# A change to a kernel

A Trainium2 kernel in Tile. Each change is traced through the code before it is run; then its result is given, and at the end why.

## The inputs

From the reference program:

~~~python
D_MODEL = 1024
BATCH = 1
SEQ = 2048
DEPTH = 1
D_MIX = D_MODEL
GLA_HEADS = 4
GLA_DV = (D_MIX // 2) // GLA_HEADS
GLA_DK = GLA_DV // 2
GLA_LOWRANK = 16
GLA_TAU = 16.0
GLA_CHUNK = 16
ATT_HEADS = 8
ATT_HD = (D_MIX - GLA_HEADS * GLA_DV) // ATT_HEADS
DILATIONS = ((128, 1), (512, 4), (2048, 16))
ATT_BLOCK = 128
N_GROUPS = 4
EXPERTS_PER_GROUP = 8
N_EXPERTS = N_GROUPS * EXPERTS_PER_GROUP
TOP_K = 2
D_FF_EXPERT = 512
MOE_BLOCK = 128
EPS = 1e-6
GLA_QK = GLA_HEADS * GLA_DK
GLA_V = GLA_HEADS * GLA_DV
ATT_W = ATT_HEADS * ATT_HD
IN_SIZES = (GLA_QK, GLA_QK, GLA_V, GLA_V, GLA_LOWRANK, ATT_W, ATT_W, ATT_W)
IN_SPLITS = tuple(sum(IN_SIZES[:i + 1]) for i in range(len(IN_SIZES) - 1))
IN_COLS = sum(IN_SIZES)
kernel_name = 'hymba_gla_dilated_hmoe'
_drawn_inputs = setup_inputs
def setup_inputs(seed: int = 0) -> dict:
    key = jax.random.key(seed)
    ks = jax.random.split(key, 17)
    nrm = jax.random.normal
    f = jnp.float32
    return {
        'x': nrm(ks[0], (BATCH, SEQ, D_MODEL), f),
        'norm1_g': 1.0 + 0.02 * nrm(ks[1], (DEPTH, D_MODEL), f),
        'w_in': nrm(ks[2], (DEPTH, D_MODEL, IN_COLS), f) * D_MODEL ** -0.5,
        'gla_gate_w2': nrm(ks[3], (DEPTH, GLA_LOWRANK, GLA_QK), f) * GLA_LOWRANK ** -0.5,
        'gla_gate_b': 0.1 * nrm(ks[4], (DEPTH, GLA_QK), f),
        'gla_norm_g': 1.0 + 0.02 * nrm(ks[5], (DEPTH, GLA_DV), f),
        'w_out': nrm(ks[6], (DEPTH, D_MIX, D_MODEL), f) * D_MIX ** -0.5,
        'norm2_g': 1.0 + 0.02 * nrm(ks[7], (DEPTH, D_MODEL), f),
        'router_group_w': nrm(ks[8], (DEPTH, D_MODEL, N_GROUPS), f) * D_MODEL ** -0.5,
        'router_group_b': 0.01 * nrm(ks[9], (DEPTH, N_GROUPS), f),
        'router_expert_w': nrm(ks[10], (DEPTH, D_MODEL, N_EXPERTS), f) * D_MODEL ** -0.5,
        'router_expert_b': 0.01 * nrm(ks[11], (DEPTH, N_EXPERTS), f),
        'expert_w1': nrm(ks[12], (DEPTH, N_EXPERTS, D_MODEL, D_FF_EXPERT), f) * D_MODEL ** -0.5,
        'expert_w3': nrm(ks[13], (DEPTH, N_EXPERTS, D_MODEL, D_FF_EXPERT), f) * D_MODEL ** -0.5,
        'expert_w2': nrm(ks[14], (DEPTH, N_EXPERTS, D_FF_EXPERT, D_MODEL), f) * D_FF_EXPERT ** -0.5,
        'final_norm_g': 1.0 + 0.02 * nrm(ks[15], (D_MODEL,), f),
    }
def setup_inputs(seed=0):
    import zlib
    import numpy as np
    out = dict(_drawn_inputs(seed))
    spreads = {}
    factors = {'gla_norm_g': 2.705,
     'router_group_b': 15.344,
     'router_expert_b': 3.781,
     'final_norm_g': 8.177,
     'norm2_g': 2.737}
    for name, (base, spread) in spreads.items():
        noise = np.random.default_rng([zlib.crc32(name.encode()), seed]).standard_normal(out[name].shape)
        drawn = base * np.exp(spread * noise) if base else spread * noise
        out[name] = jnp.asarray(drawn.astype(out[name].dtype))
    for name, factor in factors.items():
        out[name] = (out[name] * factor).astype(out[name].dtype)
    return out
~~~

## The kernel

This version passes the check below. Parts that the changes do not touch are left out, as marked.

~~~python
from contextlib import ExitStack
from functools import partial
from itertools import chain
import concourse.bass as bass
import concourse.tile as tile
from concourse import mybir
F32 = mybir.dt.float32
F32R = mybir.dt.float32r
BF = mybir.dt.bfloat16
I32 = mybir.dt.int32
AF = mybir.ActivationFunctionType
OP = mybir.AluOpType
AX = mybir.AxisListType
PSUM = bass.MemoryType.PSUM
T = 2048
D = 1024
KD = D // 128
NT = T // 128
EPS = 1e-6
SLOTS = 160
SHARES = (2.2, 1.4, 0.8)
# ... lines 22 to 27 stand in the diff
    for w in main:
        if w is None:
            units -= 1
            if units == 0:
                return
            continue
        owed += w * share
        while owed > 0:
            got = next(fill, 0)
            if got == 0:
                return
            owed -= got or 0
def drain(*steps):
    for _ in chain(*steps):
        pass
class Layer:
    def __init__(self, tc, a, scratch):
        self.tc, self.nc, self.a = tc, tc.nc, a
        s = scratch
        self.gqT = s("gqT", (256, T))
        self.gkT = s("gkT", (256, T))
        self.aqs, self.akh, self.akl = (s(n, (1024, T)) for n in ("aqs", "akh", "akl"))
        self.gv = s("gv", (T, 512))
        self.gs = s("gs", (T, 512))
        self.av = s("av", (4, T, 128))
        self.la_d = s("la_d", (T, 256))
        self.hp = s("hp", (T, D))
        self.og = s("og", (T, 512))
        self.stat = s("stat", (4, 192, 128))
        self.fac = s("fac", (4, 3, 2 * T))
        self.oT = s("oT", (512, T))
        self.n2 = s("n2", (T + 128, D))
        self.acc = s("acc", (T + 129, D))
        self.table = s("table", (NE * STRIDE, 2), I32)
        self.ovl = s("ovl", (128, 2), I32)
        self.perm = s("perm", (T, 1), I32)
        self.entries, self.loads = [], []
        self.last = None
    def pool(self, st, name, bufs, **k):
        return st.enter_context(self.tc.tile_pool(name=name, bufs=bufs, reuse_waits="tile", **k))
    def consts(self, pool):
        nc = self.nc
        self.ident = pool.tile([128, 128], F32, name="ident")
        nc.sync.dma_start(self.ident, self.a["c_ident"])
        self.mhalf = pool.tile([128, 1], F32, name="mhalf")
        nc.gpsimd.memset(self.mhalf, -0.5)
        self.warm = pool.tile([128, 1], F32, name="warm")
        nc.scalar.activation(self.warm, self.mhalf, AF.Square)
        self.ovn = pool.tile([1, 2], I32, name="ovn")
        self.over = pool.tile([1, 1], F32, name="over")
        self.late = pool.tile([128, NT], F32, name="late")
        self.pos = pool.tile([128, NT], I32, name="pos")
        self.tok = pool.tile([128, NT], I32, name="tok")
        self.cpool = pool
    def late_consts(self):
        nc, pool = self.nc, self.cpool
        for k, shape in (("tri16", (128, 128)), ("gmask", (128, 5, 64)), ("kcol", (128, 2))):
            t = pool.tile(list(shape), F32, name=k)
            nc.sync.dma_start(t if len(shape) == 2 else t.rearrange("p a b -> p (a b)"), self.a["c_" + k])
            setattr(self, k, t)
        self.kcol, self.gcol = self.kcol[:, 0:1], self.kcol[:, 1:2]
    def blanks(self):
        nc = self.nc
        zero = self.cpool.tile([128, 64], F32, name="zero")
        nc.gpsimd.memset(zero, 0.0)
        sts = [nc.gpsimd.dma_start(self.table.rearrange("(p r) c -> p (r c)", p=128), self.a["c_table"].rearrange("(p r) c -> p (r c)", p=128))]
        for t in (self.n2, self.acc):
            sts.append(nc.gpsimd.dma_start(t[T:T + 128, :].rearrange("p (a c) -> p a c", c=64), zero.unsqueeze(1).broadcast_to((128, D // 64, 64))))
        sts.append(nc.gpsimd.dma_start(self.acc[T + 128].rearrange("(p c) -> p c", c=64), zero[0:D // 64]))
        for st in sts:
            self.behind(st, self.powed, "the first tiles come first")
    def behind(self, later, earlier, reason):
        self.tc.add_manual_dep(later.ins, earlier.ins.name, mybir.DependencyInfo(mybir.DependencyClass.NoSync, mybir.DependencyReason.SCHED_ONLY), reason=reason)
    def rstd(self, out, ss, scale, eps):
        nc = self.nc
        nc.vector.tensor_scalar(out, ss, scale, eps, OP.mult, OP.add)
        self.powed = nc.gpsimd.tensor_tensor(out, out, self.mhalf.broadcast_to(out.shape) if out.shape[1] != 1 else self.mhalf, OP.pow)
    def front(self):
        tc, nc, a = self.tc, self.nc, self.a
        with ExitStack() as st:
            pool = partial(self.pool, st)
            keep = pool("a_keep", 1)
            np_ = pool("a_n", 2)
            xp = pool("a_x", 3)
            wp = pool("a_w", 2)
            sp = pool("a_st", 3)
            mps = pool("a_mps", 3, space=PSUM)
            ps1 = self.ps1 = self.pool(self.glast, "g_ps1", 3, space=PSUM, side="right")
            g1 = keep.tile([128, D], F32, name="g1")
            nc.scalar.dma_start(g1, a["norm1_g"].broadcast_to((128, D)))
            nh, nl = {}, {}
            def norm_tile(i):
# ... lines 120 to 123 left out
                x = xp.tile([128, D], F32, name="x")
# ... lines 125 to 127 left out
                self.rstd(ss, ss, 1.0 / D, EPS)
                nc.vector.scalar_tensor_tensor(x, x, ss, g1, op0=OP.mult, op1=OP.mult)
                for u in range(2):
# ... lines 131 to 135 left out
                    nc.vector.tensor_tensor(l, tp, h.bitcast(F32), OP.subtract)
                    yield 0.45
            def split_w(c0, n, hi, lo):
                src = a["w_in"][0].rearrange("(k p) c -> p k c", p=128)
                for u in range(2):
# ... lines 141 to 144 left out
                    nc.vector.tensor_tensor(lo[:, ks], raw, hi[:, ks].bitcast(F32), OP.subtract)
# ... lines 146 to 150 left out
            def dmajor(w, q, dst, row0):
                hi, lo = w
                for m in range(2):
# ... lines 154 to 162 left out
                    if dst in ("aq", "ak"):
# ... lines 164 to 169 left out
                        nc.vector.tensor_tensor(v(ol), p, v(oh).bitcast(F32), OP.subtract)
# ... lines 171 to 211 left out
            def lowrank(q):
# ... lines 213 to 224 left out
                for t2 in range(2):
# ... lines 226 to 235 left out
                    nc.vector.scalar_tensor_tensor(u, u, 0.0, e, op0=OP.min, op1=OP.subtract)
# ... lines 237 to 255 left out
            def att_cols(h, after):
# ... lines 257 to 266 left out
                for n, q in enumerate(qs):
                    yield from dmajor(wq, q, "aq", 256)
                    yield from dmajor(wk, q, "ak", 256)
                    if after:
# ... lines 271 to 281 left out
            first = gla_cols(0)
            weave(first, chain(*(norm_tile(i) for i in range(4, 8))), 0.4)
            self.blanks()
            drain(first)
# ... lines 286 to 293 left out
    def gla(self, st):
# ... lines 295 to 302 left out
        ac = keep.tile([128, 2, 4, 64], F32, name="acc")
# ... lines 304 to 315 left out
            V = io.tile([128, 2, 512], F32, name="V")
# ... lines 317 to 320 left out
        def unit(n, lt, ql, kl, V, gs):
            nc.vector.tensor_scalar(lt, lt, -640.0, None, OP.max)
            gp = ps1.tile([128, 4, 128], F32, name="t")
            for p in range(2):
                for c in range(2):
                    nc.tensor.matmul(gp[:, 2 * p + c, :], lt[:, c, p * 128:(p + 1) * 128], self.tri16, start=True, stop=True, skip_group_check=True)
            G = ew.tile([128, 512], F32, name="G", bufs=1)
            nc.scalar.copy(G, gp.rearrange("p c t -> p (c t)"))
            Gc = G.rearrange("p (c t) -> p c t", t=128)
            yield 1.5
            d = ew.tile([128, 512], F32, name="d")
            nc.vector.tensor_tensor(d.rearrange("p (c t) -> p c t", t=128), Gc[:, :, 127:128].broadcast_to((128, 4, 128)), Gc, OP.subtract)
            nc.scalar.activation(d, d, AF.Exp)
            e = ew.tile([128, 512], F32, name="f")
            nc.scalar.activation(e, G, AF.Exp)
# ... lines 336 to 343 left out
            def products(s, kx, qx):
                if s % 2 == 0:
                    box.append(lps.tile([128, 2, 2, 4, 64], F32, name="lev"))
# ... lines 347 to 358 left out
                if s < 5:
                    m = self.gmask[:, s, :].bitcast(I32).unsqueeze(1).unsqueeze(1).broadcast_to((128, 2, 4, 64))
# ... lines 361 to 363 left out
            Gb = G.rearrange("p (m l) -> p m l", l=4)
            b = ew.tile([128, 512], F32, name="d")
            nc.vector.tensor_tensor(b.rearrange("p (m l) -> p m l", l=4), Gb, Gb[:, :, 1:2].broadcast_to((128, 128, 4)), OP.subtract)
# ... lines 367 to 372 left out
            last = (kh, b)
# ... lines 374 to 379 left out
            for s, l in enumerate((4, 8, 16, 32, 64)):
                f = ew.tile([128, 512], F32, name="f")
                two = lambda t: t.rearrange("p (m two l) -> p m two l", two=2, l=l)
                fv, gv, qv, kv = two(f), two(G), two(ql), two(kl)
                ref = gv[:, :, 0, l - 1:l].broadcast_to((128, 256 // l, l))
                nc.vector.tensor_tensor(fv[:, :, 0, :], ref, gv[:, :, 0, :], OP.subtract)
                nc.vector.tensor_tensor(fv[:, :, 1, :], gv[:, :, 1, :], ref, OP.subtract)
                nc.scalar.activation(f, f, AF.Exp)
                X = ew.tile([128, 512], F32, name="X", bufs=3)
                Xv = two(X)
                products(s, *last)
                nc.vector.tensor_tensor(Xv[:, :, 0, :], kv[:, :, 0, :], fv[:, :, 0, :], OP.mult)
                nc.vector.tensor_tensor(Xv[:, :, 1, :], qv[:, :, 1, :], fv[:, :, 1, :], OP.mult)
                last = (X, X)
                yield 3.0
            products(5, *last)
# ... lines 396 to 398 left out
            for c in range(2):
# ... lines 400 to 409 left out
                if i < NT - 1:
# ... lines 411 to 437 left out
        for n in range(8):
            cur = nxt
            u = unit(n, *cur)
            for s, w in enumerate(u):
# ... lines 442 to 447 left out
    def att(self, gla, left):
# ... lines 449 to 454 left out
        KH, KL, QS = (keep.tile([128, 2, T], F32, name=x) for x in ("kh", "kl", "qs"))
        out = self.out_gla(opools, fps)
        next(out)
        V, OU, stat = {}, {}, {}
# ... lines 459 to 484 left out
        def qcols(br, blk):
# ... lines 486 to 490 left out
            return slice(blk, T, 16)
        def score(p, br, blk):
            if (br, blk) == (0, 0):
                stat[p] = pools["on"].tile([128, 3, 2, 2, 16], F32, name="st", bufs=2)
# ... lines 495 to 517 left out
        def weigh(p, br, blk, kbs, PT):
            g, b4 = divmod(blk, 4)
            if blk == 0:
                OU[p, br] = pools["on"].tile([128, T], F32, name=f"o{br}", bufs=2)
            if b4 == 0:
                po[0] = pools["ops"].tile([128, 4, 128], F32, name="po")
            for x, kb in enumerate(kbs):
                for h in range(2):
                    hs = slice(64 * h, 64 * h + 64)
                    self.last = nc.tensor.matmul(po[0][hs, b4, :], (V[p, br, 0][:, kb, hs] if br else V[p, kb // 8][:, kb % 8, hs]), PT[:, h, x, :], start=b4 == 0 and x == 0,
# ... lines 528 to 554 left out
        def shares(p):
# ... lines 556 to 563 left out
            for b in range(3):
                nc.vector.tensor_tensor(as_(f[lo, b], b), as_(mn[lo], b), tok(nd[lo], b), OP.subtract)
# ... lines 566 to 575 left out
        def combine(p, n, eng):
            c = slice(n * 512, (n + 1) * 512)
            fb = pools["sm"].tile([128, 3, 512], F32, name="fb", bufs=2)
            for h in range(2):
                nc.sync.dma_start(fb[64 * h:64 * h + 64], self.fac[p][:, h * T + n * 512:h * T + n * 512 + 512].unsqueeze(0).broadcast_to((64, 3, 512)))
# ... lines 581 to 585 left out
        def steps():
            units = [(p, br, blk) for p in range(4) for br, half in ((0, 0), (2, 0), (1, 0), (0, 1))
                     for blk in (range(16) if br else range(8 * half, 8 * half + 8))]
            late = {}
# ... lines 590 to 593 left out
            for i in range(N + 3):
                u = units[i] if i < N else None
                if u:
                    p, br, blk = u
                    one.append(score(*u))
                    if p < 3:
                        for v in {(1, 3): [(2,)], (0, 11): [(0, 0)], (0, 12): [(1,)]}.get((br, blk), ()):
                            load_v(p + 1, *v)
                        for c in {(1, 15): ((0, 512), (512, 896)), (0, 11): ((896, 1408),), (0, 15): ((1408, T),)}.get((br, blk), ()):
# ... lines 603 to 605 left out
                    if (br, blk) == (0, 15) and p < 3:
                        sh = shares(p)
                        late[i + 2] = lambda p=p: sums(p)
                        for t in (16, 17, 19):
                            late[i + t] = lambda sh=sh: next(sh, None)
                        for n in range(4):
                            late[i + 24 + 2 * n] = lambda p=p, n=n: combine(p, n, nc.gpsimd)
                if one and (len(one) > 2 or not u):
                    two.append(turn(*one.pop(0)))
                if two and (len(two) > 1 or not u):
                    weigh(*two.pop(0))
                if i in late:
                    late.pop(i)()
# ... lines 619 to 631 left out
        def tail():
            parts = iter(range(0, T, 512))
            for n, w in enumerate(gla):
# ... lines 635 to 646 left out
        for n, bufs in (("on", 1), ("sm", 1)):
            pools[n] = self.pool(right, "t_" + n, bufs, side="right")
        for n, bufs in (("masks", 1), ("v", 1), ("wk", 3)):
# ... lines 650 to 657 left out
    def out_gla(self, pools, fps):
# ... lines 659 to 662 left out
        def placed(k, ins):
            if k == 0 and self.last:
                self.behind(ins, self.last, "kept for where attention leaves the tensor engine idle")
# ... lines 666 to 669 left out
        def turn(og):
# ... lines 671 to 676 left out
            nc.vector.tensor_tensor(ol, t, oh.bitcast(F32), OP.subtract)
            return oh, ol
        cur, og = turn(load(0)), load(1)
        yield 0.45
        for i in range(NT):
            rows = slice(i * 128, (i + 1) * 128)
            oh, ol = cur
            xs = []
            for f in range(2):
                xs.append(io.tile([128, 512], F32, name="xr", bufs=4))
                nc.sync.dma_start(xs[f], a["x"][0, rows, f * 512:(f + 1) * 512])
            for f in range(2):
# ... lines 689 to 699 left out
                if f == 0 and i + 1 < NT:
                    cur, og = turn(og), load(i + 2) if i + 2 < NT else None
                    yield 0.45
            yield None
    def split_wout(self, keep, half, raws):
        nc = self.nc
        hi = keep.tile([128, 4, D], F32R, name="woh")
        lo = keep.tile([128, 4, D], F32R, name="wol")
        for n in range(8):
# ... lines 709 to 712 left out
            nc.vector.tensor_tensor(lo[:, k, c], raw, hi[:, k, c].bitcast(F32), OP.subtract)
        return hi, lo
    def mid(self, st):
# ... lines 716 to 725 left out
        g2 = keep.tile([128, D], F32, name="g2")
        nc.sync.dma_start(g2, a["norm2_g"].broadcast_to((128, D)))
# ... lines 728 to 734 left out
        rc = keep.tile([128, SLOTS + 32 + 16 + 32], F32, name="rc")
# ... lines 736 to 743 left out
        nc.vector.tensor_copy(tokm, rc[:, SLOTS + 48:].rearrange("p (t c) -> p t c", c=2))
        islot = keep.tile([128, SLOTS], BF, name="islot")
        nc.vector.tensor_copy(islot, rc[:, 0:SLOTS])
        nc.vector.tensor_copy(self.tok, rc[:, SLOTS + 32:SLOTS + 48])
        consts = rc[:, 0:32], islot, rc[:, SLOTS:SLOTS + 32], rc[:, SLOTS + 32:SLOTS + 48], tokm, tri, one
        def load(i):
# ... lines 750 to 752 left out
            h = io.tile([128, D], F32, name="h")
            self.loads.append(nc.sync.dma_start(h, self.hp[rows, :]))
            return ot, h
        def split(ot, h):
# ... lines 757 to 759 left out
            nc.vector.tensor_tensor(ol, ot, oh.bitcast(F32), OP.subtract)
            return oh, ol, h
        def project(i, between, oh, ol, h):
            rows = slice(i * 128, (i + 1) * 128)
            ss = wk.tile([128, 2], F32, name="ss")
            n2 = wk.tile([128, D], F32, name="n2")
            for f in range(2):
# ... lines 767 to 774 left out
                if f == 0:
                    between()
                    nc.vector.tensor_scalar(ss[:, 0:1], ss[:, 0:1], 1.0 / D, EPS, OP.mult, OP.add)
            nc.sync.dma_start(self.acc[rows, :], h)
            nc.vector.scalar_tensor_tensor(ss[:, 1:2], ss[:, 1:2], 1.0 / D, ss[:, 0:1], op0=OP.mult, op1=OP.add)
# ... lines 780 to 794 left out
        def logits(i, n):
            j, u0 = divmod(i, 2)
            b, at = divmod(i, 4)
            if at == 0:
                lg[b] = rt.tile([128, 4, NR], F32, name="lg")
# ... lines 800 to 819 left out
        raw = load(0)
        cur, raw = split(*raw), load(1)
        n2 = None
        def rank(i):
            nonlocal cum, ids
            for _ in range(4):
                if scatters and i < NT:
                    scatters.pop(0)()
            j, late = divmod(i - 3, 2)
            if i == NT:
                logits(i - 2, 1)
            if i >= 3 and late == 0 and j < NT // 2:
                logits(*((2 * j, 2) if i < NT else (2 * j + 1, 1)))
                if j % 2:
                    cum, ids, more = self.route(rt, sps, lg[j // 2], 2 * j - 2, 4, cum, ids, *consts)
                    scatters.extend(more)
        for i in range(NT + 2):
            yield
            if i == 2:
                rt = self.pool(st, "m_rt", 2, side="right")
            if i < NT:
                nxt, raw = (split(*raw) if i + 1 < NT else None), (load(i + 2) if i + 2 < NT else None)
                prev, n2 = n2, project(i, partial(rank, i), *cur)
                cur = nxt
# ... lines 844 to 848 left out
        self.behind(nc.scalar.activation(self.warm, self.mhalf, AF.Silu), self.exped, "the experts' function comes in before they start")
        G = [self.e_in.tile([128, D], F32, name="G", bufs=2) for _ in range(2)]
        R = self.e_in.tile([64, D], F32, name="R")
        self.first = {e: (G[e], R[32 * e:32 * e + 32], 32 * e) for e in range(2)}
        idx = rt.tile([128, 3], I32, name="idx", bufs=1)
        for p, c in ((128, slice(0, 2)), (64, slice(2, 3))):
            v = ids[0:p, 2 * c.start:2 * c.stop].rearrange("p (u c) -> p u c", c=2)
            nc.vector.scalar_tensor_tensor(idx[0:p, c], v[:, :, 0], float(T), v[:, :, 1], op0=OP.add, op1=OP.add)
        for t, x in ((R, idx[0:64, 2:3]), (G[0], idx[:, 0:1]), (G[1], idx[:, 1:2])):
            g = nc.gpsimd.indirect_dma_start(out=t, out_offset=None, in_=self.n2, in_offset=bass.IndirectOffsetOnAxis(ap=x, axis=0))
        for f in scatters:
            self.behind(f(), g, "the first experts' tokens come before the table")
        self.overflow(rt, sps, cum, one)
    def route(self, rt, sps, lg, t0, B, cum, ids, iota, islot, ebase, tokid, tokm, tri, one):
        nc = self.nc
        BIG = 1.0e30
        V = nc.vector
        tl = lambda n, *s, dt=F32: rt.tile([128, *s], dt, name=f"{n}{B}", bufs=1)
# ... lines 867 to 869 left out
        def first_max(x, n, name):
# ... lines 871 to 873 left out
            V.tensor_tensor(oh, x, bc(m, n), OP.is_equal)
# ... lines 875 to 877 left out
            V.tensor_tensor(oh, oh, bc(f, n), OP.is_equal)
# ... lines 879 to 882 left out
        V.tensor_tensor(ge, g, bc(gm, 4), OP.subtract)
        nc.scalar.activation(ge, ge, AF.Exp)
        gp = tl("gp", B)
        V.tensor_reduce(gp, ge, AX.X, OP.add)
        V.reciprocal(gp, gp)
# ... lines 888 to 897 left out
        V.tensor_tensor(d, v2, v1, OP.subtract)
# ... lines 899 to 902 left out
        V.tensor_tensor(gate[:, :, 0], p1, gp, OP.mult)
# ... lines 904 to 906 left out
        cums = rt.tile([128, B, 32], BF, name="cum", bufs=2)
# ... lines 908 to 921 left out
        for b in range(B):
            for e in range(2):
                oh = rt.tile([128, SLOTS], BF, name="oh", bufs=4)
                V.tensor_scalar(oh, islot, x[:, b, e:e + 1], None, OP.is_equal)
                for o, c, t in ((128, 0, pr[:, 128 + 2 * e:130 + 2 * e]), (32, 128, pr[32 * e:32 * e + 32, 132:134])):
                    nc.tensor.matmul(t, oh[:, c:c + o], tokm[:, t0 + b], start=False, stop=b == B - 1, skip_group_check=True)
        now = rt.tile([128, 6], F32, name="ids", bufs=2)
# ... lines 929 to 935 left out
        V.tensor_tensor(R, pb, ebase.unsqueeze(1).broadcast_to((128, B, 32)), OP.add)
        sl = tl("sl", 2, B)
        si = rt.tile([128, 2, B], I32, name=f"si{B}", bufs=2)
        for k, M in enumerate((M1, M2)):
            V.tensor_tensor(M, M, R, OP.mult)
            V.tensor_reduce(sl[:, k], M, AX.X, OP.add)
        V.tensor_copy(si, sl)
        ent = rt.tile([128, B, 2, 2], I32, name=f"ent{B}", bufs=2)
        for b in range(B):
            V.tensor_copy(ent[:, b, :, 0], tokid[:, t0 + b:t0 + b + 1].broadcast_to((128, 2)))
        V.tensor_copy(ent[:, :, :, 1].bitcast(F32), gate)
        V.tensor_copy(self.late[:, t0:t0 + B], goh[:, :, 3])
        def scatter(b, k):
            st = nc.gpsimd.indirect_dma_start(out=self.table, out_offset=bass.IndirectOffsetOnAxis(ap=si[:, k, b:b + 1], axis=0),
                                              in_=ent[:, b, k, :], in_offset=None)
            for other in self.entries:
                self.tc.declare_no_dep(st.ins, other.ins, reason="every entry has a row of its own")
            self.entries.append(st)
            return st
        return cum, now, [partial(scatter, b, k) for b in range(B) for k in range(2)]
    def overflow(self, rt, sps, cum, one):
        nc = self.nc
        V = nc.vector
        pc = sps.tile([128, 32], F32, name="sm")
        nc.tensor.matmul(pc, one, cum, start=True, stop=True)
        x = rt.tile([128, 32], F32, name="ox")
        V.tensor_scalar(x, pc, float(127 - SLOTS), 0.0, OP.add, OP.max)
        xi = rt.tile([128, 32], I32, name="oxi")
        V.tensor_copy(xi, x)
        V.tensor_scalar(xi, xi, 7, None, OP.arith_shift_right)
        V.tensor_copy(x, xi)
        end = rt.tile([128, 32], F32, name="oe")
        z = rt.tile([128, 32], F32, name="oz")
        V.memset(z, 0.0)
        V.tensor_tensor_scan(end, x, z, 0.0, OP.add, OP.add)
        k = self.kcol
        V.tensor_scalar(z, end, k, None, OP.is_le)
        e = rt.tile([128, 2], F32, name="oeb")
        V.tensor_reduce(e[:, 0:1], z, AX.X, OP.add)
        V.tensor_tensor(z, z, x, OP.mult)
        V.tensor_reduce(e[:, 1:2], z, AX.X, OP.add)
        V.tensor_tensor(e[:, 1:2], k, e[:, 1:2], OP.subtract)
        V.tensor_scalar(e[:, 1:2], e[:, 1:2], 128.0, float(SLOTS), OP.mult, OP.add)
        V.scalar_tensor_tensor(e[:, 1:2], e[:, 0:1], float(STRIDE), e[:, 1:2], op0=OP.mult, op1=OP.add)
        ei = rt.tile([128, 2], I32, name="oei")
        V.tensor_copy(ei, e)
        nc.sync.dma_start(self.ovl, ei)
        V.tensor_copy(self.ovn[:, 0:1], end[0:1, 31:32])
        V.tensor_copy(self.over, end[0:1, 31:32])
    def order(self, wk, sps):
        nc = self.nc
        V = nc.vector
        late, tok = self.late, wk.tile([128, NT], F32, name="pk", bufs=1)
        V.tensor_copy(tok, self.tok)
        tri, one = (wk.tile([128, 128], F32, name="p" + n, bufs=1) for n in "to")
        nc.sync.dma_start(tri, self.a["c_stri"])
        V.memset(one, 1.0)
        ps = sps.tile([128, 2, NT], F32, name="r")
        nc.tensor.matmul(ps[:, 0], tri, late, start=True, stop=False, skip_group_check=True)
        nc.tensor.matmul(ps[:, 1], one, late, start=False, stop=True, skip_group_check=True)
        before, end, pos, x = (wk.tile([128, NT], F32, name="p" + n, bufs=1) for n in "bepx")
        V.memset(x, 0.0)
        V.tensor_tensor_scan(end, ps[:, 1], x, 0.0, OP.add, OP.add)
        V.tensor_tensor(before, end, ps[:, 1], OP.subtract)
        V.tensor_tensor(before, before, ps[:, 0], OP.add)
        V.tensor_scalar(x, tok, -1.0, float(T - 1), OP.mult, OP.add)
        V.tensor_tensor(x, x, late, OP.mult)
        V.tensor_tensor(x, x, tok, OP.add)
        V.tensor_tensor(pos, x, before, OP.subtract)
        V.tensor_copy(self.pos, pos)
        V.tensor_scalar(self.pos, self.pos, 7, None, OP.arith_shift_right)
        V.tensor_copy(x, self.pos)
        V.tensor_scalar(pos, pos, 16.0, None, OP.mult)
        V.scalar_tensor_tensor(pos, x, float(1 - T), pos, op0=OP.mult, op1=OP.add)
        V.tensor_copy(self.pos, pos)
        V.tensor_scalar(tok, tok, end[:, NT - 1:NT], float(T), OP.add, OP.is_lt)
        again = self.over
        V.tensor_scalar(end[0:1, 0:1], end[0:1, NT - 1:NT], float(T - 128 * NB), None, OP.is_gt)
        V.tensor_tensor(again, again, end[0:1, 0:1], OP.add)
        V.tensor_scalar(again, again, 0.0, float(NB), OP.is_gt, OP.mult)
        V.tensor_copy(self.ovn[:, 1:2], again)
        return tok
    def moe_raw(self):
        self.moest = ExitStack()
        self.rp = self.pool(self.moest, "e_raw", 6, side="right")
        self.firstst = ExitStack()
        self.e_in = self.pool(self.firstst, "e_in", 1, side="right")
    def moe(self):
        tc, nc, a = self.tc, self.nc, self.a
        with self.moest as st:
            pool = partial(self.pool, st)
            rp = self.rp
            keep = pool("e_keep", 1)
            fg = keep.tile([128, D], F32, name="fg")
            wp = pool("e_w", 5)
            gp = pool("e_g", 2)
            mm = pool("e_mm", 4, space=PSUM)
            tps = pool("e_tps", 1, space=PSUM)
            rps = pool("e_rps", 2, space=PSUM)
            acc4 = self.acc.rearrange("t (g c) -> (t g) c", g=4)
            table = self.table.rearrange("(e r) c -> r e c", e=NE)
            itA = keep.tile([128, NE, 2], I32, name="it")
            irA = keep.tile([128, NE, 2], I32, name="ir")
            i4A = keep.tile([128, NE], I32, name="i4")
            def entries(es):
                ld = [nc.sync.dma_start(itA[:, es], table[0:128, es])]
                for g in range(4):
                    ld.append(nc.sync.dma_start(irA[32 * g:32 * g + 32, es], table[128:160, es]))
                for l in ld:
                    for st in self.entries:
                        tc.add_manual_dep(l.ins, st.ins.name, mybir.DependencyInfo(mybir.DependencyClass.Sync, mybir.DependencyReason.DATA),
                                          reason="the whole table is read")
                f4 = gp.tile([128, NE], F32, name="f4", bufs=1)
                nc.vector.tensor_copy(f4[:, es], irA[:, es, 0])
                nc.vector.tensor_scalar(f4[:, es], f4[:, es], 4.0, self.gcol, OP.mult, OP.add)
                nc.vector.tensor_copy(i4A[:, es], f4[:, es])
            places = keep.tile([128, NT], I32, name="places")
            soon = keep.tile([128, NT], I32, name="soon")
            def order():
                nc.sync.dma_start(fg, a["final_norm_g"].unsqueeze(0).broadcast_to((128, D)))
                free = self.order(gp, rps)
                sts = []
                for b in range(NT):
                    st = nc.gpsimd.indirect_dma_start(out=self.perm, out_offset=bass.IndirectOffsetOnAxis(ap=self.pos[:, b:b + 1], axis=0),
                                                      in_=self.tok[:, b:b + 1], in_offset=None)
                    for other in sts:
                        tc.declare_no_dep(st.ins, other.ins, reason="every token has a row of its own")
                    sts.append(st)
                l = nc.sync.dma_start(places, self.perm.rearrange("(p j) c -> p (j c)", p=128))
                for st in sts:
                    tc.add_manual_dep(l.ins, st.ins.name, mybir.DependencyInfo(mybir.DependencyClass.Sync, mybir.DependencyReason.DATA),
                                      reason="the whole table is read")
                x = gp.tile([128, NT], F32, name="pf", bufs=1)
# ... lines 1069 to 1075 stand in the diff
                if j < NB:
# ... lines 1077 to 1082 stand in the diff
                for n, (_, x) in enumerate(some):
                    junk = gp.tile([128, D], BF, name="junk", bufs=1)
# ... lines 1085 to 1091 stand in the diff
                    g = nc.gpsimd.indirect_dma_start(out=a["out"][0], out_offset=bass.IndirectOffsetOnAxis(ap=at, axis=0), in_=x, in_offset=None)
                    if isinstance(j, int):
                        for other in gives:
                            tc.declare_no_dep(g.ins, other.ins, reason="every token is in one block")
                        gives.append(g)
            def pairs(js):
                out = []
                for n in range(0, len(js), 2):
                    raw = rp.tile([128, 2, D], F32, name="raw")
                    out.append([take(j, raw[:, u]) for u, j in enumerate(js[n:n + 2])])
                return out
            def added(st, e):
                if e is not None and e >= 24:
                    for other in takes:
                        tc.declare_no_dep(st.ins, other.ins, reason="no tokens of the last group")
                    adds.append(st)
            def weights(e, after={}):
                parts = []
                for name, kk, n in (("expert_w1", 8, 512), ("expert_w3", 8, 512), ("expert_w2", 4, 1024)):
                    w = a[name][0, e] if isinstance(e, int) else a[name][0, bass.ds(e, 1)].rearrange("o k n -> (o k) n")
                    w = w.rearrange("(k p) n -> p k n", p=128)
                    for half in range(2):
                        ks = slice(half * kk // 2, (half + 1) * kk // 2)
                        parts.append((w[:, ks, :], kk // 2, n))
                out = []
                for part, (src, kk, n) in enumerate(parts[i] for i in (0, 2, 1, 3, 4, 5)):
                    raw = rp.tile([128, kk, n], F32, name="raw")
                    ld = nc.sync.dma_start(raw, src)
                    if isinstance(e, int) and e == 0:
                        self.behind(ld, self.loads[3 + 2 * part], "the loads of the tiles before the experts come first")
                    hi = wp.tile([128, kk, n], F32R, name="hi")
                    lo = wp.tile([128, kk, n], F32R, name="lo")
                    split = nc.scalar.copy(hi, raw), nc.vector.tensor_tensor(lo, raw, hi.bitcast(F32), OP.subtract)
                    if part in after:
                        for later, earlier in after[part]:
                            self.behind(split[later], earlier, "what the tensor engine waits for comes first")
                    out.append((raw, hi, lo))
                w1a, w3a, w1b, w3b, w2a, w2b = out
                return (w1a, w1b), (w3a, w3b), (w2a, w2b)
            def gather(e):
                G = gp.tile([128, D], F32, name="G", bufs=3)
                nc.gpsimd.indirect_dma_start(out=G, out_offset=None, in_=self.n2,
                                             in_offset=bass.IndirectOffsetOnAxis(ap=itA[:, e, 0:1], axis=0))
                R = gp.tile([32, D], F32, name="R")
                nc.gpsimd.indirect_dma_start(out=R, out_offset=None, in_=self.n2,
                                             in_offset=bass.IndirectOffsetOnAxis(ap=irA[0:32, e, 0:1], axis=0))
                return G, R
            def turn(G, R, at=0):
                tp = tps.tile([128, KD, 128], F32, name="tp")
                for k in range(KD):
                    nc.tensor.transpose(tp[:, k, :], G[:, k * 128:(k + 1) * 128], self.ident)
                nh = gp.tile([128, KD, 128], F32R, name="nh")
                nl = gp.tile([128, KD, 128], F32R, name="nl")
                self.turned = nc.scalar.copy(nh, tp), nc.vector.tensor_tensor(nl, tp, nh.bitcast(F32), OP.subtract)
# ... lines 1146 to 1150 left out
                nr = gp.tile([128, KD, 32], F32, name="nr")
                nc.vector.tensor_copy(nr, tr)
                return nh, nl, nr
            def up(w, x):
                nh, nl, nr = x
                ps = []
                for m in range(2):
                    p = mm.tile([128, 512], F32, name="mm")
                    ps.append(p)
# ... lines 1160 to 1175 left out
                h = gp.tile([128, 512], F32, name="h")
# ... lines 1177 to 1179 left out
                if nr is not None:
                    hr = gp.tile([128, 256], F32, name="hr")
# ... lines 1182 to 1184 left out
            def across(h, hr):
# ... lines 1186 to 1188 left out
                hh = gp.tile([128, 4, 128], F32R, name="hh")
                hl = gp.tile([128, 4, 128], F32R, name="hl")
                self.crossed = nc.scalar.copy(hh, tp), nc.vector.tensor_tensor(hl, tp, hh.bitcast(F32), OP.subtract)
                ht = None
                if hr is not None:
# ... lines 1194 to 1196 left out
                    ht = gp.tile([128, 2, 2, 32], F32, name="ht")
                    nc.vector.tensor_copy(ht, tr.rearrange("p c (u s) -> p u c s", u=2))
                return hh, hl, ht
            def down(w2, x, it, irs, e=None):
                hh, hl, ht = x
                y = yp.tile([128, D], F32, name="y", bufs=2)
                gate = it[:, 1:2].bitcast(F32)
# ... lines 1204 to 1215 left out
                added(nc.gpsimd.indirect_dma_start(out=self.acc, out_offset=bass.IndirectOffsetOnAxis(ap=it[:, 0:1], axis=0),
                                                   in_=y, in_offset=None, compute_op=OP.add), e)
                if ht is not None:
                    ir, i4 = irs
                    pr = rps.tile([128, 256], F32, name="r")
                    for k in range(4):
                        raw = w2[k // 2][0]
                        for g in range(4):
                            nc.tensor.matmul(pr[32 * g:32 * g + 32], ht[:, k // 2, k % 2, :], raw[:, k % 2, g * 256:g * 256 + 256],
                                             start=k == 0, stop=k == 3, skip_group_check=True, tile_position=(0, 32 * g))
                    yr = yp.tile([128, 256], F32, name="yr", bufs=2)
                    nc.vector.tensor_scalar(yr, pr, ir[:, 1:2].bitcast(F32), None, OP.mult)
                    added(nc.gpsimd.indirect_dma_start(out=acc4, out_offset=bass.IndirectOffsetOnAxis(ap=i4, axis=0),
                                                       in_=yr, in_offset=None, compute_op=OP.add), e)
            G = self.first
            x = turn(*G.pop(0))
            entries(slice(0, NE))
            held = {0: lambda: {p: list(enumerate(self.turned))[p < 4:] for p in range(2, 6)},
                    1: lambda: {p: list(enumerate(self.crossed))[p < 2:] for p in range(1, 6)}}
            for e in range(NE):
                w1, w3, w2 = weights(e, held.get(e, lambda: {})())
                if e + 2 < NE:
                    G[e + 2] = gather(e + 2)
                h = across(*up((w1, w3), x))
                if e + 1 < NE:
                    x = turn(*G.pop(e + 1))
                    for t, c in zip(self.turned, self.crossed):
                        self.behind(t, c, "what the tensor engine waits for comes first")
                if e == 0:
                    self.firstst.close()
                    yp = pool("e_y", 1)
                down(w2, h, itA[:, e], (irA[:, e], i4A[:, e:e + 1]), e)
                if e == 1:
                    order()
            some = [[take(j, gp.tile([128, D], F32, name="G", bufs=3)) for j in range(3)]] + pairs(range(3, NB))
            finish(some.pop(0))
            n = nc.values_load(self.ovn[:, 0:1], min_val=0, max_val=64)
            ov = gp.tile([1, 256], I32, name="ov", bufs=1)
            nc.sync.dma_start(ov, self.ovl.rearrange("k c -> (k c)").unsqueeze(0))
            with tc.For_i(0, n, 1) as i:
                cur = gp.tile([1, 2], I32, name="cur", bufs=1)
                nc.vector.tensor_copy(cur, ov[:, bass.ds(i * 2, 2)])
                e = nc.values_load(cur[:, 0:1], engines=[mybir.EngineType.SP], min_val=0, max_val=31)
                r = nc.values_load(cur[:, 1:2], engines=[mybir.EngineType.Activation], min_val=0, max_val=NE * STRIDE - 128)
                it = gp.tile([128, 2], I32, name="itx", bufs=1)
                nc.scalar.dma_start(it, self.table[bass.ds(r, 128)])
                gx = gp.tile([128, D], F32, name="G", bufs=3)
                nc.gpsimd.indirect_dma_start(out=gx, out_offset=None, in_=self.n2,
                                             in_offset=bass.IndirectOffsetOnAxis(ap=it[:, 0:1], axis=0))
# ... lines 1265 to 1272 stand in the diff
                nc.vector.tensor_copy(it, places[:, bass.ds(i, 1)])
                x = gp.tile([128, D], F32, name="G", bufs=3)
                nc.gpsimd.indirect_dma_start(out=x, out_offset=None, in_=self.acc, in_offset=bass.IndirectOffsetOnAxis(ap=it, axis=0))
                finish([(it, x)])
def constants():
    import numpy as np
    c = {}
    i = np.arange(128)
    c["ident"] = np.eye(128)
    c["tri16"] = (i[:, None] <= i[None, :]) / 16.0
    j, q = i[:, None] % 64, np.arange(64)[None, :]
    gm = [(j // 4 == q // 4) & (j <= q)]
    for l in (4, 8, 16, 32):
        gm.append((q // l == j // l + 1) & (j // l % 2 == 0))
    c["gmask"] = np.stack(gm, 1)
    am = []
    for pos in (4 * (i % 32) + i // 32, i, i):
        qp, kp = i[:, None], pos[None, :]
        am.append(np.where(np.concatenate([kp >= qp, kp <= qp], 1), 0.0, -1.0e30))
    c["amask"] = np.stack(am, 1)
    tok = np.arange(16) * 128 + i[:, None]
    row = lambda v: v + 0 * i[:, None]
    c["rconst"] = np.concatenate([row(np.arange(SLOTS)), row(np.arange(32) * STRIDE), tok,
                                  np.stack([tok - T - i[:, None], row(i[:, None] + np.zeros(16))], 2).reshape(128, 32)], 1)
    c["kcol"] = np.stack([i, i // 32], 1)
    c["stri"] = i[:, None] < i[None, :]
    tab = np.zeros((NE * STRIDE, 2), np.int32)
    tab[:, 0] = T + np.arange(NE * STRIDE) % STRIDE % 128
    return {"table": tab} | {k: np.ascontiguousarray(v.reshape(128, -1), dtype=np.float32) for k, v in c.items()}
def build(tc, a, scratch, start=None, stop=None):
    L = Layer(tc, a, scratch)
    with tc.tile_pool(name="consts", bufs=1) as cp:
        L.consts(cp)
        L.glast = ExitStack()
        gla = iter(())
        if start in (None, "front"):
            gla = L.front()
        if stop == "front":
            drain(gla)
            L.glast.close()
            return
        left = ExitStack()
        if start in (None, "front", "att"):
            right, last = L.att(gla, left)
        else:
            right, last = ExitStack(), lambda n: None
# ... lines 1319 to 1321 left out
        if stop == "att":
            for n in range(1, 4):
                last(n)
# ... lines 1325 to 1327 left out
        for i, _ in enumerate(L.mids):
            if i < 3:
                last(i + 1)
# ... lines 1331 to 1339 left out
def kernel(**inputs):
# ... lines 1341 to 1347 left out
    a["out"] = nc.dram_tensor("out", (1, T, D), F32, kind="ExternalOutput").ap()
# ... lines 1349 to 1354 left out
~~~

## The check

Each version is built for the chip and then run in the instruction-level simulator with its race detector on. The run must end, and the outputs must be finite and agree with the reference within bounds. A version can fail by a data race, a semaphore race, a deadlock, NaN or inf, wrong values, a read of memory that it has not written, or a refusal by the build. The simulator fills memory that was never written with NaN and refuses most reads of bytes that still belong to an earlier tile. Tile gives a tile its slot at its first write; tiles of one tag take their slots in the order in which the code first writes them, while other ready work may be reordered; a deadlock over slots is found when the kernel is built.

## Change 1, to the kernel above

~~~diff
--- before.py
+++ after.py
@@ -22,6 +22,7 @@
 NE = 32
 STRIDE = SLOTS + 128 * ((T - SLOTS + 127) // 128)
 NB = 11
+LATE, LT = 2, -1
 COL = dict(gq=0, gk=256, gv=512, gr=1024, glr=1536, aq=1552, ak=2064, av=2576)
 def weave(main, fill, share, units=0):
     owed = 0.0
@@ -1069,7 +1070,7 @@
                 nc.vector.tensor_scalar(x, places, float(-T - 128), None, OP.add)
                 nc.vector.tensor_tensor(x, x, free, OP.mult)
                 nc.vector.tensor_scalar(soon, x, float(T + 128), None, OP.add)
-            adds, takes, gives = [], [], []
+            adds, takes, gives, ends = [], [], [], []
             def take(j, x):
                 at = (soon if j < NB else places)[:, j:j + 1]
                 t = nc.gpsimd.indirect_dma_start(out=x, out_offset=None, in_=self.acc, in_offset=bass.IndirectOffsetOnAxis(ap=at, axis=0))
@@ -1077,6 +1078,7 @@
                     for other in adds:
                         tc.declare_no_dep(t.ins, other.ins, reason="no tokens of the last group")
                     takes.append(t)
+                ends.append(t)
                 return j, x
             def finish(some, after=None):
                 ss = gp.tile([128, 4], F32, name="ss")
@@ -1085,7 +1087,7 @@
                     nc.scalar.activation(junk, x, AF.Square, accum_out=ss[:, n:n + 1])
                 self.rstd(ss[:, 0:len(some)], ss[:, 0:len(some)], 1.0 / D, EPS)
                 if after:
-                    self.behind(self.powed, after, "the last experts' tokens come first")
+                    self.behind(self.powed, after, "the last loads come first")
                 for n, (j, x) in enumerate(some):
                     nc.vector.scalar_tensor_tensor(x, x, ss[:, n:n + 1], fg, op0=OP.mult, op1=OP.mult)
                     at = places[:, j:j + 1] if isinstance(j, int) else j
@@ -1265,8 +1267,9 @@
                 w1, w3, w2 = weights(e)
                 x = turn(gx, None)
                 down(w2, across(*up((w1, w3), x)), it, None)
-            for x in some + pairs(range(NB, NT)):
-                finish(x)
+            late = pairs(range(NB, NT))
+            for n, x in enumerate(some + late):
+                finish(x, ends[LT] if LATE <= n < len(some) else None)
             n = nc.values_load(self.ovn[:, 1:2], min_val=0, max_val=NB)
             with tc.For_i(0, n, 1) as i:
                 it = gp.tile([128, 1], I32, name="ita", bufs=1)
~~~

### Trace

1. The diff, hunk by hunk.
   - Module level: `LATE, LT = 2, -1`. Plain integers, no buffer.
   - `adds, takes, gives, ends = [], [], [], []`: one new Python list in `moe`.
   - `take`: `ends.append(t)` for every `j`, outside the `if j < NB`. It holds the gather instruction only.
   - `finish`: the text of a reason.
   - The final loop: `late = pairs(range(NB, NT))` is named, then `finish(x, ends[LT] if LATE <= n < len(some) else None)`. This adds manual edges from a gather to some `self.powed`; tags `raw`, `ss`, `junk` and the GpSimd queue are concerned.

2. Which edges arise? `some` starts as one list of three takes (j = 0..2) plus `pairs(range(3, NB))`, js 3..10, four pairs. `finish(some.pop(0))` leaves `len(some)` = 4. `late` comes from js 11..15: [11,12], [13,14], [15], three entries. `enumerate(some + late)` gives n = 0..6. The condition holds for n = 2 and n = 3 (pairs 7,8 and 9,10). At n = 0, 1 and 4..6, `after` is None.

3. Which instruction is `ends[LT]`? `late` is built before the loop, so all 16 takes are in `ends`, and index -1 is the gather of j = 15. That gather was traced earlier in program order than both pows, so each edge runs forward. Both ends lie between the two `tc.For_i` loops, so no edge crosses a loop boundary. The second loop calls `finish([(it, x)])` without `after`.

4. Are the operands usable by `behind`? It reads `later.ins` and `earlier.ins.name`. `self.powed` is assigned in `rstd` just before the test, from `nc.gpsimd.tensor_tensor`; `blanks` already reads the same attribute's `.ins.name`. `t` is an `indirect_dma_start` result, whose `.ins` is used in `declare_no_dep`. Both exist when used.

5. Can the edge close a cycle over `raw`? `rp` has 6 buffers. `some` holds four, and the loop's weight tiles are released after their uses, leaving two. Pair [11,12] takes the fifth, [13,14] the sixth, and [15] is the seventh: its gather must wait until one is freed. The first to be freed is that of n = 0 (3,4). Its release needs the Square, the pow, the `scalar_tensor_tensor` and the two scatters of `finish` n = 0. None has the new edge, since 0 < `LATE`. So gather 15 waits on n = 0, and the pow of n = 2 waits on gather 15: a chain, not a ring. Had the edge begun at n = 0, the ring would have closed; with 2 it does not.

6. Does another tag carry a wait back into n = 0? `ss` comes from `gp` with 2 buffers. The tile of n = 0 follows the finish before the loop, which has no edge. The `ss` of n = 2 needs that of n = 0, and n = 3 needs n = 1; both finish without gather 15. The `ss` of n = 4 needs that of n = 2, thus gather 15, which needs only n = 0. `junk` has one buffer, but the Square writing it does not depend on its own group's pow, so Squares proceed in order. The Square of n = 6 is behind them and gather 15 does not await it. No ring.

7. Could the GpSimd queue order make one? The scheduler may place pow 0, scatters 3 and 4, gather 15, then pows 2 and 3. The skill says GpSimd is FIFO per core; in that order each waited-on instruction precedes its waiter. Gathers 11 to 14 have slots free and precede without needing the delayed pows.

8. Does a NoSync edge hide a needed wait? It is added beside the data dependencies: Square to `tensor_scalar` to pow to `scalar_tensor_tensor` remain tracked. Gather 15 writes its own `raw` tile, and the pow writes `ss`; they share no bytes, so no completion wait is needed between them. The Trainium skill's warning about DMA completion therefore has nothing to act on here.

9. Are the `declare_no_dep` sets changed? `takes` still receives only j < 11, and `ends` feeds no exemption. Late gathers keep their dependence on every add to `acc`, including the overflow loop's. Values and indices are those of the same operations in the same program order, only later for two pairs.

10. Weighing: no fault was found. The riskiest place is gather 15 in the seventh `raw` tile under the new edge; `LATE <= n` closes it, since n = 0 and n = 1 free buffers without it. The forecast is a pass.

Verdict before the run: it passes the check (chance of passing: 94 in 100).

### Result

The version deadlocked.

~~~text
DeadlockException: Deadlock detected!
Tile raw_20992 (needed by I-20952, BassTileLoopBlock from kernel.py::1257) is waiting for a slot of tag 'raw' (without tag= or offset=, a tile's tag is its name) of pool 'e_raw' (bufs=6); only 2 of that tag's slots are held (by raw_20901, raw_20908), but this control-flow block can't start until as many are free as its body uses.
If the tiles on a line above must be live at the same time, raise bufs= for their tag or give some of them another tag.
  line 1354, in kernel: with tile.TileContext(nc, schedule_with_timeline_sim=True) as tc:
~~~

## Why change 1 failed

Another version passed the same check. Against the failing version (the hunks that bear on the fault; 4 others are left out):

~~~diff
--- before.py
+++ after.py
@@ -21,8 +21,7 @@
 SHARES = (2.2, 1.4, 0.8)
 NE = 32
 STRIDE = SLOTS + 128 * ((T - SLOTS + 127) // 128)
-NB = 11
-LATE, LT = 2, -1
+NB = (T - 8 * SLOTS // 2) // 128
 COL = dict(gq=0, gk=256, gv=512, gr=1024, glr=1536, aq=1552, ak=2064, av=2576)
 def weave(main, fill, share, units=0):
     owed = 0.0
@@ -1070,7 +1064,7 @@
                 nc.vector.tensor_scalar(x, places, float(-T - 128), None, OP.add)
                 nc.vector.tensor_tensor(x, x, free, OP.mult)
                 nc.vector.tensor_scalar(soon, x, float(T + 128), None, OP.add)
-            adds, takes, gives, ends = [], [], [], []
+            adds, takes, gives = [], [], []
             def take(j, x):
                 at = (soon if j < NB else places)[:, j:j + 1]
                 t = nc.gpsimd.indirect_dma_start(out=x, out_offset=None, in_=self.acc, in_offset=bass.IndirectOffsetOnAxis(ap=at, axis=0))
@@ -1078,16 +1072,13 @@
                     for other in adds:
                         tc.declare_no_dep(t.ins, other.ins, reason="no tokens of the last group")
                     takes.append(t)
-                ends.append(t)
                 return j, x
-            def finish(some, after=None):
+            def finish(some):
                 ss = gp.tile([128, 4], F32, name="ss")
                 for n, (_, x) in enumerate(some):
                     junk = gp.tile([128, D], BF, name="junk", bufs=1)
                     nc.scalar.activation(junk, x, AF.Square, accum_out=ss[:, n:n + 1])
                 self.rstd(ss[:, 0:len(some)], ss[:, 0:len(some)], 1.0 / D, EPS)
-                if after:
-                    self.behind(self.powed, after, "the last loads come first")
                 for n, (j, x) in enumerate(some):
                     nc.vector.scalar_tensor_tensor(x, x, ss[:, n:n + 1], fg, op0=OP.mult, op1=OP.mult)
                     at = places[:, j:j + 1] if isinstance(j, int) else j
@@ -1251,12 +1242,14 @@
                     order()
             some = [[take(j, gp.tile([128, D], F32, name="G", bufs=3)) for j in range(3)]] + pairs(range(3, NB))
             finish(some.pop(0))
-            n = nc.values_load(self.ovn[:, 0:1], min_val=0, max_val=64)
-            ov = gp.tile([1, 256], I32, name="ov", bufs=1)
+            for x in some + pairs(range(NB, NT)):
+                finish(x)
+            n = nc.values_load(self.ovn, min_val=0, max_val=64)
+            ov = gp.tile([1, 384], I32, name="ov", bufs=1)
             nc.sync.dma_start(ov, self.ovl.rearrange("k c -> (k c)").unsqueeze(0))
             with tc.For_i(0, n, 1) as i:
-                cur = gp.tile([1, 2], I32, name="cur", bufs=1)
-                nc.vector.tensor_copy(cur, ov[:, bass.ds(i * 2, 2)])
+                cur = gp.tile([1, 3], I32, name="cur", bufs=1)
+                nc.vector.tensor_copy(cur, ov[:, bass.ds(i * 3, 3)])
                 e = nc.values_load(cur[:, 0:1], engines=[mybir.EngineType.SP], min_val=0, max_val=31)
                 r = nc.values_load(cur[:, 1:2], engines=[mybir.EngineType.Activation], min_val=0, max_val=NE * STRIDE - 128)
                 it = gp.tile([128, 2], I32, name="itx", bufs=1)
@@ -1267,16 +1260,13 @@
                 w1, w3, w2 = weights(e)
                 x = turn(gx, None)
                 down(w2, across(*up((w1, w3), x)), it, None)
-            late = pairs(range(NB, NT))
-            for n, x in enumerate(some + late):
-                finish(x, ends[LT] if LATE <= n < len(some) else None)
-            n = nc.values_load(self.ovn[:, 1:2], min_val=0, max_val=NB)
-            with tc.For_i(0, n, 1) as i:
-                it = gp.tile([128, 1], I32, name="ita", bufs=1)
-                nc.vector.tensor_copy(it, places[:, bass.ds(i, 1)])
-                x = gp.tile([128, D], F32, name="G", bufs=3)
-                nc.gpsimd.indirect_dma_start(out=x, out_offset=None, in_=self.acc, in_offset=bass.IndirectOffsetOnAxis(ap=it, axis=0))
-                finish([(it, x)])
+                m = nc.values_load(cur[:, 2:3], min_val=0, max_val=NT)
+                with tc.For_i(0, m, 1) as j:
+                    it = gp.tile([128, 1], I32, name="ita", bufs=1)
+                    nc.vector.tensor_copy(it, places[:, bass.ds(j, 1)])
+                    x = gp.tile([128, D], F32, name="G", bufs=3)
+                    nc.gpsimd.indirect_dma_start(out=x, out_offset=None, in_=self.acc, in_offset=bass.IndirectOffsetOnAxis(ap=it, axis=0))
+                    finish([(it, x)])
 def constants():
     import numpy as np
     c = {}
~~~

The overflow loop and two delayed finishes wait on each other. The first `For_i` body calls `weights(e)`, which takes six `raw` tiles, and `rp` has 6 buffers. The message gives the rule: the block "can't start until as many are free as its body uses". So every `raw` buffer must be free first.

Before the loop, `pairs(range(3, NB))` fills four of them. Their finishes are written after the loop, but touch nothing the loop body writes, so the scheduler may run them ahead of it. That is what protected the kernel before the change.

The change puts the pow of n = 2 and n = 3 behind `ends[LT]`, the gather of block 15. That gather reads `self.acc`, to which the loop's `down` adds, with no `declare_no_dep` for j ≥ NB, and its `raw` tile comes after the loop's. So gather 15 waits for the loop, the two pows for gather 15, and the loop for their two pairs. `raw_20901` and `raw_20908` are likely pairs (7,8) and (9,10).

The repair drops `LATE`, `LT`, `ends` and `after`, and writes `for x in some + pairs(range(NB, NT))` before the loop. No finish waits on a gather behind the loop any longer, so this cures it.

On a chip. The build stops while the instructions are being ordered, so no program exists and nothing reaches a chip.

The trace in hindsight. Step 5 went wrong. It says "the loop's weight tiles are released after their uses, leaving two", and so lets four held pairs stand beside the loop. `weights` makes six `raw` tiles per trip: 4 + 6 = 10 against 6 buffers. The only way the loop can start is for all four finishes to run before it, and the edge forbids that for two. `bufs` of `e_raw`, the six parts and the place of `late = pairs(...)` after the loop are all printed.

Step 3's "no edge crosses a loop boundary" looked only at where the lines stand. A finish free to move ahead of the loop was tied to a gather that cannot. Step 6 repeats the error with "gather 15, which needs only n = 0", although step 9 itself states that late gathers keep their dependence on the overflow loop's adds. That dependence was half of the cycle and was never joined to the slot count. Step 7's queue order likewise left the loop out. Step 10 rests its forecast on the same miscount: `LATE <= n` spares only the finishes of n = 0 and n = 1, while the loop needs the buffers of all four pairs.

To carry over. When an ordering edge ties work that can run before a control-flow block to an instruction that depends on the block, count the slots that work holds against all the slots the block's body needs free before it starts.
